# A change to a kernel

A Trainium2 kernel in Tile. Each change is traced through the code before it is run; then its result is given, and at the end why.

## The inputs

From the reference program:

~~~python
D_MODEL = 1024
BATCH = 1
SEQ = 256
DEPTH = 2
HEAD_DIM = 64
N_RWKV_HEADS = 8
D_RWKV = N_RWKV_HEADS * HEAD_DIM
N_DIFF_HEADS = 4
D_DIFF = N_DIFF_HEADS * 2 * HEAD_DIM
DECAY_LORA = 64
AAA_LORA = 64
GATE_LORA = 128
RWKV_COLS = 3 * D_RWKV + DECAY_LORA + AAA_LORA + GATE_LORA
AB_COLS = RWKV_COLS + 3 * D_DIFF
RWKV_GN_EPS = 64e-5
ROPE_THETA = 500000.0
ROPE_DIM = HEAD_DIM // 4
Q_BLOCK = 128
CHUNK = 128
GMLP_GROUPS = 8
D_GMLP = D_MODEL
D_FF = 2816
CONV_W = 3
N_AB = (DEPTH + 1) // 2
N_C = DEPTH // 2
DEEPNORM_ALPHA = (2 * DEPTH) ** 0.25
DEEPNORM_BETA = (8 * DEPTH) ** -0.25
GRID_W = 64
CTX_LEN = 256
EPS = 1e-6
NEG_BIG = -1e30
LB_FLOOR = 1e-30
N_BRANCH = 3
BRANCH_WIDTH = D_MODEL // 2
FOURIER_GROUPS = 4
FOURIER_WIDTH = BRANCH_WIDTH
FOURIER_GROUP_DIM = FOURIER_WIDTH // FOURIER_GROUPS
ATTN_HEADS = BRANCH_WIDTH // HEAD_DIM
ATTN_KV_HEADS = ATTN_HEADS // 4
ATTN_WIDTH = ATTN_HEADS * HEAD_DIM
KV_WIDTH = ATTN_KV_HEADS * HEAD_DIM
WINDOW = 128
BLOCK = 128
def setup_inputs(seed=0):
    out = dict(first_inputs(seed))
    for name, value in second_inputs(seed + 1).items():
        if name != "x":
            out[name + "_2"] = value
    return out
def setup_inputs(seed=0):
    import zlib
    import numpy as np
    out = dict(_drawn_inputs(seed))
    spreads = {}
    factors = {'ab_w2': 8.0,
     'ab_k_k': 8.0,
     'ab_k_a': 7.64,
     'ab_lnx_g': 7.168,
     'ab_lnx_b': 8.0,
     'ab_lam_q1': 4.671,
     'ab_lam_k1': 7.075,
     'ab_lam_q2': 4.602,
     'ab_lam_k2': 6.369,
     'ab_subln_g': 5.317,
     'c_b_in': 8.0,
     'c_ln_g': 6.485,
     'c_ln_b': 8.0,
     'c_b_s': 4.903,
     'ln1_b': 3.574,
     'ffn_conv_b': 8.0,
     'ln2_b': 3.637,
     'ctx_2': 3.973,
     'norm1_g_2': 8.0,
     'norm2_g_2': 4.62,
     'q_norm_g_2': 8.0,
     'k_norm_g_2': 8.0,
     'attn_sink_2': 8.0,
     'hgrn_lb_logits_2': 8.0,
     'hgrn_norm_g_2': 8.0}
    for name, (base, spread) in spreads.items():
        noise = np.random.default_rng([zlib.crc32(name.encode()), seed]).standard_normal(out[name].shape)
        drawn = base * np.exp(spread * noise) if base else spread * noise
        out[name] = __import__('jax').numpy.asarray(drawn.astype(out[name].dtype))
    for name, factor in factors.items():
        out[name] = (out[name] * factor).astype(out[name].dtype)
    return out
~~~

## The kernel

This version passes the check below. Parts that the changes do not touch are left out, as marked.

~~~python
import math
from contextlib import ExitStack
import numpy as np
import concourse.bass as bass
import concourse.tile as tile
from concourse import mybir
F32 = mybir.dt.float32
F32R = mybir.dt.float32r
U8 = mybir.dt.uint8
AF = mybir.ActivationFunctionType
ALU = mybir.AluOpType
AX = mybir.AxisListType
PSUM = bass.MemoryType.PSUM
D = 1024
S = 256
KC = D // 128
D_FF = 2816
FC = D_FF // 128
FF_GROUPS = ((0, 8), (8, 8), (16, 6))
ALPHA = math.sqrt(2.0)
NEG = -1e30
QPERM = (0, 4, 1, 5, 2, 6, 3, 7)
DECAY_C = -0.5 * math.exp(-0.5)
COLS = (
# ... lines 25 to 34 left out
COL_AT = {}
# ... lines 36 to 39 left out
NCOLS = _o
ROWS = [("lnx_g", 512), ("lnx_b", 512), ("subln", 128), ("lam", 256)]
ROWS2 = [("qn0", 64), ("qn1", 64), ("kn0", 64), ("kn1", 64), ("sink0", 8), ("sink1", 8)]
ROWS3 = [("c_b_v", 1024), ("c_b_s", 1024)]
def _offs(rows):
    at, o = {}, 0
    for n, c in rows:
        at[n] = (o, c)
        o += c
    return at, o
ROW_AT, NROWS = _offs(ROWS)
ROW2_AT, NROWS2 = _offs(ROWS2)
ROW3_AT, NROWS3 = _offs(ROWS3)
def _pack_b(w):
    k, n = w.shape
    return np.ascontiguousarray(
        w.reshape(k // 128, 128, n // 128, 128).transpose(2, 1, 0, 3)
    ).reshape(n // 128, 128, k)
def _pack_a(w):
    k, n = w.shape
    return np.ascontiguousarray(
        w.reshape(k // 512, 4, 128, n // 256, 256).transpose(3, 0, 2, 1, 4)
    ).reshape(n // 256 * (k // 512), 128, 1024)
def _pack_c(w):
    k, n = w.shape
    return np.ascontiguousarray(
        w.reshape(k // 256, 2, 128, n // 512, 512).transpose(3, 0, 2, 1, 4)
    ).reshape(n // 512 * (k // 256), 128, 1024)
def _col(v):
    return np.asarray(v).reshape(-1, 128).T
# ... lines 70 to 194 left out
class Kern:
    def __init__(self, tc, A, out, es, upto=None, dbg=None):
# ... lines 197 to 201 left out
        mk = lambda n, b, **k: es.enter_context(tc.tile_pool(name=n, bufs=b, **k))
# ... lines 203 to 211 left out
    def tt(self, out, a, b, op, eng=None):
        (eng or self.dve).tensor_tensor(out, a, b, op)
    def mul(self, out, a, b, eng=None):
        (eng or self.dve).tensor_tensor(out, a, b, ALU.mult)
    def add(self, out, a, b, eng=None):
        (eng or self.dve).tensor_tensor(out, a, b, ALU.add)
    def sub(self, out, a, b, eng=None):
        (eng or self.dve).tensor_tensor(out, a, b, ALU.subtract)
    def ts(self, out, a, s1, s2=None, op0=ALU.mult, op1=ALU.add, eng=None):
        if s2 is None:
            (eng or self.dve).tensor_scalar(out, a, s1, None, op0)
        else:
            (eng or self.dve).tensor_scalar(out, a, s1, s2, op0, op1)
    def stt(self, out, a, s, b, op0, op1):
        self.dve.scalar_tensor_tensor(out, a, s, b, op0, op1)
    def fn(self, out, a, f, bias=0.0, scale=1.0, **k):
        self.act.activation(out, a, f, bias=bias, scale=scale, **k)
    def psum(self, pool, name):
        return pool.tile([128, 512], F32, name=name, tag=pool.name if hasattr(pool, "name") else name)
    def pmm(self):
        return self.pm.tile([128, 512], F32, name="mm")
    def pss(self):
        return self.pS.tile([128, 512], F32, name="ss")
    def pst(self):
        return self.pT.tile([128, 512], F32, name="st")
    def psf(self):
        return self.pF.tile([128, 512], F32, name="sf")
    def col(self, name, i=0, n=1):
        o, c = COL_AT[name]
        return self.cols[:, o + i:o + i + n]
    def mm(self, out, lhsT, rhs, start=True, stop=True, **k):
        return self.pe.matmul(out, lhsT, rhs, start=start, stop=stop, **k)
    def run_after(self, first, calls):
        for call in calls:
            with self.tc.high_priority():
                nxt = call()
            self.tc.add_manual_dep(
                nxt.ins, first.ins.name,
                mybir.DependencyInfo(mybir.DependencyClass.NoSync, mybir.DependencyReason.DATA), reason="mm_run")
            first = nxt
    def mm_run(self, calls):
        self.run_after(self.mm(*calls[0][:3], **calls[0][3]),
                       [lambda c=c: self.mm(*c[:3], **c[3]) for c in calls[1:]])
    def tr(self, out, in_):
        p = in_.shape[0]
        return self.pe.transpose(out, in_, self.ident[:p, :p])
    def rsqrt(self, out, v, eps):
        if eps:
            self.pool.tensor_scalar(out, v, eps, None, ALU.add)
        self.pool.tensor_tensor(out, out, self.mhalf.to_broadcast(list(out.shape)), ALU.pow)
    def dump(self, name, ap):
        if name in self.dbg:
            self.nc.sync.dma_start(self.dbg[name], ap)
    def consts(self):
        nc, A, cp = self.nc, self.A, self.cp
        dq = nc.gpsimd
        def ld(name, src, shape, dt=F32, q=None):
            t = cp.tile(shape, dt, name=name)
            (q or dq).dma_start(t, src)
            return t
        self.cols = ld("cols", A["cols"], [128, NCOLS])
        self.ident = ld("ident", A["k_ident"], [128, 128])
# ... lines 274 to 276 left out
        self.mhalf = cp.tile([128, 1], F32, name="mhalf")
        self.pool.memset(self.mhalf, -0.5)
        self.ones = cp.tile([128, 128], F32, name="ones")
        self.pool.memset(self.ones, 1.0)
        self.q4 = ld("q4", A["k_q4"], [128, 1])
    def wload(self, ap, n=1024, pool=None, eng=None):
        raw = self.wr.tile([128, 1024], F32, name="wraw")
        self.nc.sync.dma_start(raw[:, :n], ap)
        hi = (pool or self.wh).tile([128, 1024], F32R, name="whi")
        lo = (pool or self.wl).tile([128, 1024], F32R, name="wlo")
        self.split(hi[:, :n], lo[:, :n], raw[:, :n], eng)
        return hi, lo
    def split(self, hi, lo, src, eng=None):
        self.act.copy(hi, src)
        self.sub(lo, src, hi.bitcast(F32), eng)
    def w_stat(self, out, hi, lo, xh, xl, nk, start=True, stop=True, k0=0):
        for k in range(nk):
            wh, wl = hi[:, k * 128:(k + 1) * 128], lo[:, k * 128:(k + 1) * 128]
            a, b = xh[:, k0 + k], xl[:, k0 + k]
            self.mm(out, wh, a, start=start and k == 0, stop=False)
            self.mm(out, wh, b, start=False, stop=False)
            self.mm(out, wl, a, start=False, stop=stop and k == nk - 1)
    def w_stat_steps(self, out, hi, lo, xh, xl, nk):
        for k in range(0, nk, 2):
            self.w_stat(out, hi[:, k * 128:], lo[:, k * 128:], xh, xl, 2, k == 0, k == nk - 2, k)
            yield
    def w_stat_k(self, items, xh, xl, nk=KC):
        for k in range(nk):
            for out, hi, lo, first in items:
                wh, wl = hi[:, k * 128:(k + 1) * 128], lo[:, k * 128:(k + 1) * 128]
                a, b = xh[:, k], xl[:, k]
                self.mm(out, wh, a, start=first and k == 0, stop=False, skip_group_check=True)
                self.mm(out, wh, b, start=False, stop=False, skip_group_check=True)
                self.mm(out, wl, a, start=False, stop=k == nk - 1, skip_group_check=True)
    def w_mov(self, outs, hi, lo, xh, xl, nk, ncol, toks, first, last, k0=0):
        for i, t in enumerate(toks):
            for k in range(nk):
                wh, wl = hi[:, k * ncol:(k + 1) * ncol], lo[:, k * ncol:(k + 1) * ncol]
                a, b = xh[:, k0 + k, t * 128:(t + 1) * 128], xl[:, k0 + k, t * 128:(t + 1) * 128]
                self.mm(outs[i], a, wh, start=first and i % 2 == 0 and k == 0, stop=False, skip_group_check=True)
                self.mm(outs[i], a, wl, start=False, stop=False, skip_group_check=True)
                self.mm(outs[i], b, wh, start=False, stop=last and k == nk - 1, skip_group_check=True)
    def w_wide(self, out, hi, lo, xh, xl, k0, t, first, last):
        for k in range(2):
            wh, wl = hi[:, k * 512:(k + 1) * 512], lo[:, k * 512:(k + 1) * 512]
            a, b = (x[:, k0 + k, t * 128:(t + 1) * 128] for x in (xh, xl))
            self.mm(out, a, wh, start=first and k == 0, stop=False)
            self.mm(out, a, wl, start=False, stop=False)
            self.mm(out, b, wh, start=False, stop=last and k == 1)
    def wide_gemm(self, w, cb, xh, xl):
        banks = [self.pmm(), self.pmm()]
        for kk in range(4):
            hi, lo = self.wload(w[cb * 4 + kk])
            for t in range(2):
                self.w_wide(banks[t], hi, lo, xh, xl, 2 * kk, t, kk == 0, kk == 3)
        return banks
    def nat_gemm(self, w, cb, xh, xl, toks, nh=2):
        banks = [self.pmm() for _ in range(len(toks) // 2)]
        outs = [banks[i // 2][:, (i % 2) * 256:(i % 2) * 256 + 256] for i in range(len(toks))]
        for h in range(nh):
            hi, lo = self.wload(w[cb * nh + h])
            self.w_mov(outs, hi, lo, xh, xl, 4, 256, toks, h == 0, h == nh - 1, k0=4 * h)
        return [b.rearrange("p (t c) -> p t c", t=2) for b in banks]
    def first_block(self):
        tc, nc, A = self.tc, self.nc, self.A
        with ExitStack() as es:
            mk = lambda n, b: es.enter_context(tc.tile_pool(name=n, bufs=b))
# ... lines 344 to 346 left out
            z = fz.tile([128, 2 * D], F32, name="z")
            xh = self.fx.tile([128, KC, S], F32R, name="xh")
            xl = self.fx.tile([128, KC, S], F32R, name="xl")
            with tc.tile_pool(name="xt", bufs=1) as xp:
                xraw = xp.tile([128, KC * S], F32, name="xraw")
# ... lines 352 to 361 left out
            yh, yl, late = self.mix0(xh, xl, head, fz.tile([128, 512], F32, name="y1"))
# ... lines 363 to 365 left out
            self.hw = self.hw_es.enter_context(tc.tile_pool(name="hw", bufs=2, side="right"))
# ... lines 367 to 371 left out
            with tc.tile_pool(name="gy", bufs=1) as yp:
# ... lines 373 to 380 left out
    def norm_rows(self, i):
        rows = self.lr.tile([128, 2, D], F32, name="lrow")
        self.nc.sync.dma_start(rows.rearrange("p a c -> p (a c)"),
                                 self.A["lnrows"][i:i + 1].partition_broadcast(128))
        return rows
# ... lines 386 to 402 left out
    def z_add(self, z, cb, t, ps, scale):
        zs = z[:, t * D + cb * 512:t * D + cb * 512 + 512]
        self.stt(zs, zs, scale, ps, ALU.mult, ALU.add)
    def layer_norm(self, z, nm, l, rows, final=None):
# ... lines 407 to 413 left out
        for t in range(2):
            st = lp.tile([128, 2, 6], F32, name=f"st{t}")
            mv = lp.tile([128, 2], F32, name=f"mv{t}")
            rs = lp.tile([128, 1], F32, name=f"rs{t}")
# ... lines 418 to 428 left out
        if not final:
            xh = self.fx.tile([128, KC, S], F32R, name="xh")
            xl = self.fx.tile([128, KC, S], F32R, name="xl")
        for k in range(KC):
# ... lines 433 to 438 left out
            xf = lp.tile([128, S], F32, name="xf", bufs=3)
# ... lines 440 to 453 left out
    def do_later(self, n):
        for _ in range(min(n, len(self.later))):
            self.later.pop(0)()
    def conv_ffn(self, l, xh, xl, z, hook):
        A = self.A
        with ExitStack() as es:
            mk = lambda n, b: es.enter_context(self.tc.tile_pool(name=n, bufs=b))
            hp, gp = mk("ffh", 2), mk("ffg", 2)
            for c0, n in FF_GROUPS:
                hh = hp.tile([128, 8, S], F32R, name="hh")
                hl = hp.tile([128, 8, S], F32R, name="hl")
                for cp in range(n // 2):
# ... lines 466 to 476 left out
                    gt = gp.tile([128, 2, S + 2], F32, name="gt")
                    self.pool.memset(gt[:, :, 0:2], 0.0)
                    self.act.copy(gt[:, :, 2:], banks[0].rearrange("p (j t) -> p j t", j=2))
                    cv = gp.tile([128, 2, S], F32, name="cv")
# ... lines 481 to 486 left out
                    th = gp.tile([128, 2, S], F32, name="th")
# ... lines 488 to 513 left out
    def gmlp(self, yp, xh, xl):
        A, nc = self.A, self.nc
        with ExitStack() as es:
            mk = lambda n, b: es.enter_context(self.tc.tile_pool(name=n, bufs=b))
            gp, rp, tp = mk("gm", 1), mk("gr", 1), mk("gt", 2)
            wst = gp.tile([128, 8, 128], F32, name="wst")
            nc.sync.dma_start(wst, A["w_s"].rearrange("p (g t) -> p g t", g=8))
            triu = gp.tile([128, 128], F32, name="triu")
            nc.sync.dma_start(triu, A["k_triu"])
            rows = gp.tile([128, NROWS3], F32, name="rows3")
            nc.sync.dma_start(rows, A["rows3"].partition_broadcast(128))
            bv, bs = rows[:, :1024], rows[:, 1024:].rearrange("p (g t) -> p g t", g=8)
            v = gp.tile([128, 2, D], F32, name="v")
            uT = gp.tile([128, KC, S], F32, name="uT")
# ... lines 528 to 534 left out
            st = rp.tile([128, 2, 2, 6], F32, name="st")
            mv = rp.tile([128, 2, 2], F32, name="mv")
            rs = rp.tile([128, 2], F32, name="rs")
# ... lines 538 to 559 left out
            yh = yp.tile([128, KC, S], F32R, name="yh")
            yl = yp.tile([128, KC, S], F32R, name="yl")
            def mix(kp):
                ps = self.pst()
                m = tp.tile([128, 2, 2, 128], F32, name="m")
# ... lines 565 to 584 left out
    def shift_mix(self, pool, bank, chunks, tag):
        n = len(chunks)
        pr = pool.tile([128, 2, S + 1], F32, name="pr")
        self.pool.memset(pr[:, :, 0:1], 0.0)
        self.act.copy(pr[:, :n, 1:], bank.rearrange("p (j t) -> p j t", j=2)[:, :n])
        d = pool.tile([128, 2, S], F32, name="d")
        self.sub(d[:, :n], pr[:, :n, 0:S], pr[:, :n, 1:])
        xs = pool.tile([128, 2, S], F32, name=tag)
        for j, c in enumerate(chunks):
            self.stt(xs[:, j], d[:, j], self.col("mu", c), pr[:, j, 1:], ALU.mult, ALU.add)
        return xs
    def mix0(self, xh, xl, head, y1):
        A, nc, tc = self.A, self.nc, self.tc
        with ExitStack() as es:
            mk = lambda n, b, e=es: e.enter_context(tc.tile_pool(name=n, bufs=b))
            wk = mk("wk", 1)
            rows = wk.tile([128, NROWS], F32, name="rows")
            row = lambda n: rows[:, ROW_AT[n][0]:ROW_AT[n][0] + ROW_AT[n][1]]
            wmask = wk.tile([128, 512], F32, name="wmask")
            wlev = wk.tile([128, 6, 64], F32, name="wlev")
            ident2 = wk.tile([128, 64], F32, name="ident2")
            rope = wk.tile([128, 2, 2, 8], F32, name="rope")
            reset = wk.tile([128, S], F32, name="reset")
            self.pool.memset(reset, 1.0)
            self.pool.memset(reset.rearrange("p (c t) -> p c t", t=64)[:, :, 0:1], 0.0)
            hc = wk.tile([128, 4, 4], F32, name="hc")
# ... lines 611 to 614 left out
            ar = wk.tile([128, 4, 2, 256], F32, name="ar")
            bt = wk.tile([128, 4, S], F32, name="bt")
            kt = wk.tile([128, 4, S], F32, name="kt")
            vn = wk.tile([128, 2, 512], F32, name="vn")
            bn = wk.tile([128, 2, 512], F32, name="bn")
            kn = wk.tile([128, 2, 512], F32, name="kn")
            gn = wk.tile([128, 2, 512], F32, name="gn")
            pend = wk.tile([128, 4, 4], F32, name="pend")
            bon = wk.tile([128, 2, 8], F32, name="bon")
            wr = A["w_rwkv"]
            def proj(chunks, tiles=(None, None)):
                ps = self.pmm()
                for j, c in enumerate(chunks):
                    hi, lo = tiles[j] or self.wload(wr[c])
                    self.w_stat(ps[:, j * 256:(j + 1) * 256], hi, lo, xh, xl, KC)
                return ps
            df = mk("df", 1)
            qT = df.tile([128, 4, S], F32, name="qT")
            kT = df.tile([128, 4, S], F32, name="kT")
            vd = df.tile([128, 2, 512], F32, name="vd")
            with ExitStack() as es2:
# ... lines 636 to 638 left out
                wlora = p1.tile([128, 512], F32, name="wlora")
                nc.sync.dma_start(wlora, A["w_lora"])
                wg2 = p1.tile([128, 512], F32, name="wg2")
                nc.sync.dma_start(wg2, A["w_g2"])
                xsl = self.shift_mix(p1, proj((12, 13), head), (12, 13), "xsl")
                lt = p1.tile([128, 2, S], F32, name="lt")
# ... lines 645 to 651 left out
                for j in range(4):
# ... lines 653 to 658 left out
                    thw = pp.tile([128, S], F32, name="thw")
                    tha = pp.tile([128, S], F32, name="tha")
# ... lines 661 to 663 left out
                    G = pp.tile([128, S], F32, name="G")
                    self.dve.tensor_tensor_scan(G, reset, thw, 0.0, ALU.mult, ALU.add)
                    P = pp.tile([128, 4, 65], F32, name="P")
                    self.pool.memset(P[:, :, 0:1], 1.0)
                    self.fn(P[:, :, 1:65], G.rearrange("p (c t) -> p c t", t=64), AF.Exp)
                    Pi = pp.tile([128, S], F32, name="Pi")
                    self.fn(Pi, G, AF.Exp, scale=-1.0)
                    self.pool.tensor_copy(pend[:, j], P[:, :, 64])
                    kk = pp.tile([128, S], F32, name="kk")
                    self.ts(kk, k, self.col("k_k", j))
                    sq = pp.tile([128, S], F32, name="sq")
# ... lines 675 to 678 left out
                    rk = pp.tile([128, 4], F32, name="rk")
                    self.ts(rk, ps[:, 0:4], 1e-24, op0=ALU.max)
                    self.rsqrt(rk, rk, 0.0)
                    rb = pp.tile([128, 4, 64], F32, name="rb")
# ... lines 683 to 738 left out
            self.yh = self.fx.tile([128, KC, S], F32R, name="xh")
            self.yl = self.fx.tile([128, KC, S], F32R, name="xl")
# ... lines 741 to 745 left out
    def wkv(self, es, side, ar, bt, kt, vn, bn, kn, gn, pend, bon, wmask, wlev, ident2, row, y1):
        mk = lambda n, b: es.enter_context(self.tc.tile_pool(name=n, bufs=b))
        mp, qp = mk("wm", 16), mk("wq", 1)
        inv = ExitStack()
        tp = inv.enter_context(self.tc.tile_pool(name="wt", bufs=2))
        ap_ = inv.enter_context(self.tc.tile_pool(name="wa", bufs=1))
        Ms = [[], []]
        Q = [[None, None], [None, None]]
# ... lines 754 to 758 left out
        def each(f):
            calls = [lambda i=i, e=e: f(i, e) for i in range(4) for e in es_]
            self.run_after(calls[0](), calls[1:])
        turn = 0
        for t, g in groups:
            m0 = ap_.tile([128, 4, 64], F32, name=f"m0{t}{g}")
            for jj, j in enumerate((2 * g, 2 * g + 1)):
# ... lines 766 to 771 left out
                for i, ps in enumerate(banks):
                    for e in es_:
                        self.act.copy(m0[e, 2 * jj + i], ps[e, e])
                    m = mp.tile([128, 3, 128], F32, name="M")
                    self.mul(m.rearrange("p a b -> p (a b)"), ps[:, 128:512], wmask[:, 128:512])
                    Ms[t].append(m)
            q = qp.tile([128, 4, 64], F32, name=f"Q{t}{g}")
# ... lines 779 to 781 left out
        for t, g in groups:
            pt_ = v4(self.pst())
            each(lambda i, e: self.mm(pt_[e, i], Q[t][g][e, i], self.ident[e, e]))
            T = ap_.tile([128, 4, 64], F32, name=f"T{t}{g}")
            self.act.copy(T, pt_)
            Ts[t][g] = T
        for lev in range(1, 6):
            for t, g in groups:
                q, T = Q[t][g], Ts[t][g]
                N = tp.tile([128, 4, 64], F32, name="N", bufs=3)
# ... lines 792 to 794 left out
                Z = tp.tile([128, 4, 64], F32, name="Z", bufs=3)
# ... lines 796 to 811 left out
        for t in range(2):
# ... lines 813 to 815 left out
            X0 = cp.tile([128, 512], F32, name="X0")
            self.act.copy(X0, ps)
            X0s.append(X0)
            Us.append(cp.tile([128, 512], F32, name="U"))
        states = []
        def step(t, c):
# ... lines 822 to 844 left out
            sn = cp.tile([128, 4, 64], F32, name="S", bufs=4)
# ... lines 846 to 852 left out
        def y_start(t):
            py = [self.pmm(), self.pmm()]
            for h in range(8):
                self.mm(py[h % 2][:, o64(h)], Ms[t][h][:, 2], vn[:, t, hv(h)], start=h < 2, stop=False,
                        skip_group_check=True)
            return py
        def y_mm(t, py):
            M, U = Ms[t], Us[t]
            for c in range(2):
                for h in range(8 if t or c else 0):
                    j, e = je(h)
                    self.mm(py[h % 2][64 * c:64 * c + 64, o64(h)], ar[e, j, t, 128 + 64 * c:192 + 64 * c],
                            states[2 * t + c - 1][e, j], start=False, stop=False, skip_group_check=True)
            for h in range(8):
                self.mm(py[h % 2][:, o64(h)], M[h][:, 0], U[:, hv(h)], start=False, stop=True, skip_group_check=True)
        def y_norm(t, py, y=None):
            if y is None:
                y = cp.tile([128, 512], F32, name="y", bufs=1)
            yv = y.rearrange("p (h v) -> p h v", h=8)
            b8 = lambda ap: ap.unsqueeze(2).to_broadcast([128, 8, 64])
            s8 = cp.tile([128, 8], F32, name="s8")
# ... lines 874 to 878 left out
            sq = cp.tile([128, 512], F32, name="sq")
# ... lines 880 to 901 left out
        py = y_start(0)
# ... lines 903 to 908 left out
        py = y_start(1)
# ... lines 910 to 914 left out
    def to_feat(self, y, c0, t):
        ps = self.pst()
        for i in range(4):
            self.tr(ps[:, i * 128:(i + 1) * 128], y[:, i * 128:(i + 1) * 128])
        pv = ps.rearrange("p (i t) -> p i t", i=4)
        h = self.yh[:, c0:c0 + 4, t * 128:(t + 1) * 128]
        self.act.copy(h, pv)
        self.sub(self.yl[:, c0:c0 + 4, t * 128:(t + 1) * 128], pv, h.bitcast(F32))
    def diff_proj(self, df, dq, xh, xl, rope, qT, kT, vd):
        A = self.A
        for i, dst in ((0, qT), (1, kT)):
            n = dq.tile([128, 2, 512], F32, name="qn")
# ... lines 927 to 933 left out
            tmp = dq.tile([128, 4, 2, 8, 8], F32, name="tmp")
# ... lines 935 to 949 left out
    def diff_attn(self, da, d1, qT, kT, vd, row):
        lr = row("lam").rearrange("p (i d) -> p i d", d=64)
        lam = d1.tile([128, 2], F32, name="lam")
        lt = d1.tile([128, 2, 64], F32, name="ltmp")
# ... lines 954 to 956 left out
        nlam = d1.tile([128, 1], F32, name="nlam")
# ... lines 958 to 960 left out
        sg = d1.tile([128, 128], F32, name="sg")
        self.ts(sg, row("subln"), (1.0 - lam_init) * math.sqrt(128.0))
        def scores(t, h):
            nk = 128 * (t + 1)
            pv = [self.pmm(), self.pmm()]
            mx = da.tile([128, 2], F32, name="mx")
# ... lines 967 to 975 left out
            sm = da.tile([128, 2], F32, name="sm")
            E = da.tile([128, 2, S], F32, name="E")
# ... lines 978 to 981 left out
            at = da.tile([128, S], F32, name="at")
# ... lines 983 to 985 left out
        def values(t, h, at, po):
            nk = 128 * (t + 1)
            pt = self.pst()
            for k in range(t + 1):
                self.tr(pt[:, k * 128:(k + 1) * 128], at[:, k * 128:(k + 1) * 128])
            aT = da.tile([128, S], F32, name="aT")
            self.act.copy(aT[:, :nk], pt[:, :nk])
            for k in range(t + 1):
                self.mm(po[:, h * 128:(h + 1) * 128], aT[:, k * 128:(k + 1) * 128],
                        vd[:, k, h * 128:(h + 1) * 128], start=k == 0, stop=k == t)
        def finish(t, po):
            o = da.tile([128, 4, 128], F32, name="o", bufs=1)
            ss = da.tile([128, 4], F32, name="ssq")
            for h in range(4):
                self.fn(o[:, h], po[:, h * 128:(h + 1) * 128], AF.Square, accum_out=ss[:, h:h + 1])
            self.rsqrt(ss, ss, 128 * 1e-5)
            self.mul(o, po.rearrange("p (h d) -> p h d", h=4), ss.unsqueeze(2).to_broadcast([128, 4, 128]))
            self.mul(o, o, sg.unsqueeze(1).to_broadcast([128, 4, 128]))
            self.dump(f"yd{t}", o)
            return lambda: self.to_feat(o.rearrange("p h d -> p (h d)"), 4, t)
# ... lines 1006 to 1022 left out
    def modulation_setup(self):
        cp = self.cp
        c2 = cp.tile([128, KC, 2], F32, name="c2")
        t2 = cp.tile([128, KC, 2], F32, name="t2")
        self.pool.tensor_copy(c2[:, :, 0], self.col("c", 0, 8))
        self.pool.tensor_copy(c2[:, :, 1], self.col("c_ctx", 0, 8))
        self.fn(t2, c2, AF.Tanh, scale=0.5)
        self.ts(t2, t2, 0.5, 0.5)
        self.cs = cp.tile([128, KC, 32], F32, name="cs")
        self.pool.memset(self.cs, 0.0)
        self.mul(self.cs[:, :, 0:2], c2, t2)
        self.modT = [cp.tile([128, 48, 2], F32, name=f"mod{l}") for l in (0, 1)]
    def fill(self, n):
        while n and self.fillers:
            try:
                next(self.fillers[0])
                n -= 1
            except StopIteration:
                self.fillers.pop(0)
    def modulation(self, l, quads):
        for qd in quads:
            ps = self.psf()
            for k in range(KC):
                raws = []
                for i in range(2):
                    raw = self.wr.tile([128, 1024], F32, name="wraw")
# ... lines 1049 to 1055 left out
            m4 = self.wr.tile([128, 1024], F32, name="wraw")[:, :512]
# ... lines 1057 to 1066 left out
    def second_setup(self):
        A, nc = self.A, self.nc
        mk = lambda n, b: self.es.enter_context(self.tc.tile_pool(name=n, bufs=b, side="right"))
        cp = mk("c2", 1)
        self.X = cp.tile([128, KC, 2 * S], F32, name="X")
        self.hh = cp.tile([128, KC, 2 * S], F32R, name="hh2")
        self.hl = cp.tile([128, KC, 2 * S], F32R, name="hl2")
        def ld(name, src, shape, dt=F32):
            t = cp.tile(shape, dt, name=name)
            nc.sync.dma_start(t, src)
            return t
# ... lines 1078 to 1083 left out
        self.hmask = cp.tile([128, 7, 128], U8, name="hmask")
        with self.tc.tile_pool(name="hm", bufs=1, side="right") as hp:
            hm = hp.tile([128, 7, 128], F32, name="hm")
# ... lines 1087 to 1089 left out
        self.g1 = cp.tile([128, 2, KC, 2], F32, name="g1")
# ... lines 1091 to 1096 left out
    def lower_bounds(self, cp):
        l0, l1 = self.col("lb0", 0, 8), self.col("lb1", 0, 8)
        e = cp.tile([128, 2, 8], F32, name="lbe")
        m = cp.tile([128, 8], F32, name="lbm")
# ... lines 1101 to 1106 left out
        p = cp.tile([128, 2, 8], F32, name="lbp")
        self.mul(p, e, m.unsqueeze(1).to_broadcast([128, 2, 8]))
        lb = cp.tile([128, 2, 8], F32, name="lb")
# ... lines 1110 to 1112 left out
        co = cp.tile([128, 4, 2, 8], F32, name="lbc")
# ... lines 1114 to 1120 left out
    def norm_pool(self):
        return self.tc.tile_pool(name="an", bufs=2, side="right")
    def ss_new(self):
        self.ssb, self.ssq, self.ss_open = self.pst(), [], set()
    def ss_chunk(self, ap, k, s):
        sl = slice(s * S, s * S + S)
        sq = ap.tile([128, S], F32, name=f"sq{s}", bufs=4)
# ... lines 1128 to 1138 left out
    def norm_half(self, ap, l, n, s):
        mod, o, sl = self.modT[l], 24 * (n - 1), slice(s * S, s * S + S)
        A = ap.tile([128, KC], F32, name="A")
        self.stt(A, mod[:, o + 8:o + 16, s], 1.0, self.col(f"n{n}g{l}", 0, 8), ALU.add, ALU.mult)
        part = ap.tile([128, S], F32, name="v")
# ... lines 1144 to 1147 left out
        rs = ap.tile([128, 2], F32, name="rs")
# ... lines 1149 to 1151 left out
        for t in range(2):
            dg = ap.tile([128, 128], F32, name="dg")
            self.ts(dg, self.ident, rs[:, t:t + 1])
            self.mm(bc[:, t * 128:(t + 1) * 128], self.ones, dg)
        for k in range(KC):
            v = ap.tile([128, S], F32, name="v")
            f = ap.tile([128, S], F32, name="f")
# ... lines 1159 to 1168 left out
    def head_gemm(self, banks, tiles, T, x_first=True):
        halves = range(T // S) if x_first else reversed(range(T // S))
        for s in halves:
            sl = slice(s * S, s * S + S)
            self.w_stat_k([(b[:, sl], hi, lo, True) for b, (hi, lo) in zip(banks, tiles)],
                          self.hh[:, :, sl], self.hl[:, :, sl])
    def head_load(self, w):
        self.head_es = ExitStack()
        pool = self.head_es.enter_context(self.tc.tile_pool(name="hw", bufs=2, side="right"))
        return lambda: [self.wload(w[c], pool=pool if c < 2 else None) for c in range(3)]
    def res_chunks(self, l, m, T, w, xh, xl, gate, norm=None, head=None, out=None):
        halves = [slice(s * S, s * S + S) for s in range(T // S)]
        tail = 3 if norm and T > S else 0
        def res(c, ps, s):
            sl = halves[s]
            self.stt(self.X[:, c, sl], ps[:, sl], gate(c, s), self.X[:, c, sl], ALU.mult, ALU.add)
            if norm:
                self.ss_chunk(ap, c, s)
            if out and c in (3, 6, 7):
                self.store(out, *{3: (0, 4), 6: (4, 3), 7: (7, 1)}[c])
        with ExitStack() as es:
# ... lines 1190 to 1210 left out
            for s in range(len(halves)):
                sl = halves[s]
                for c, (hi, lo), ps in todo:
                    self.w_stat(ps[:, sl], hi, lo, xh[:, :, sl], xl[:, :, sl], KC)
# ... lines 1215 to 1219 left out
    def layer(self, l, head=None):
        tc, A = self.tc, self.A
        T = 2 * S if l == 0 else S
        ns, nt = T // S, T // 128
        self.ts(self.g1[:, l], self.modT[l][:, 16:24], 0.5)
        mk = lambda e, n, b, **k: e.enter_context(tc.tile_pool(name=n, bufs=b, **k))
        hh, hl = self.hh, self.hl
        with ExitStack() as es:
# ... lines 1228 to 1230 left out
            brA = [bp.tile([128, 4, T], F32R, name=f"brA{p}") for p in "hl"]
            es4 = ExitStack()
            vp = mk(es4, "vp", 1)
            brB = [vp.tile([128, 4, T], F32R, name=f"brB{p}") for p in "hl"]
            vn = vp.tile([128, 4, 512], F32, name="vn")
# ... lines 1236 to 1239 left out
            with ExitStack() as es1:
                right = mk(es1, "fo1", 1, side="right"), mk(es1, "fob", 2, side="right")
                with ExitStack() as es2:
# ... lines 1243 to 1249 left out
                    for t in range(4):
                        for _ in range(ns):
                            next(fo)
                        next(at)
                    next(fo, None)
                    es1.close()
                    acc = mk(es3, "acc", 1, side="right").tile([128, KC, T], F32, name="acc")
                    side = self.merge(l, 0, T, brA, acc, tgp)
                    steps = 0
                    for _ in at:
                        for _ in range(2 // ns):
                            next(side, None)
                        steps += 1
# ... lines 1263 to 1266 left out
            brA = [bp.tile([128, 4, T], F32R, name=f"brA{p}") for p in "hl"]
# ... lines 1268 to 1271 left out
            mx = [mp.tile([128, KC, T], F32R, name=f"m{p}") for p in "hl"]
# ... lines 1273 to 1277 left out
        with ExitStack() as es:
            up, rp = mk(es, "ff", 2), mk(es, "fr", 2)
            for g in range(4):
                uh = up.tile([128, KC, T], F32R, name="uh")
                ul = up.tile([128, KC, T], F32R, name="ul")
                def act(c, ps):
                    r = rp.tile([128, T], F32, name="r")
                    q = rp.tile([128, T], F32, name="q", bufs=1)
                    self.fn(r, ps[:, :T], AF.Relu)
                    self.mul(q, r, r)
                    self.fn(uh[:, c], r, AF.Square)
                    self.sub(ul[:, c], q, uh[:, c].bitcast(F32))
# ... lines 1290 to 1297 left out
                for c in range(c0, KC):
# ... lines 1299 to 1301 left out
                    act(c, ps)
                last = g == 3 and l == 0
                tiles = self.res_chunks(l, 5, T, A[f"w_ff2{l}"][g * 8:g * 8 + 8], uh, ul,
                                        lambda c, s: self.modT[l][:, 40 + c, s:s + 1],
                                        *(((1, 1), self.head_load(A["w_gate1"])) if last else ()),
                                        out=mk(es, "ot", 2) if g == 3 and l == 1 else None)
        return tiles
    def gates_head(self, l, T, tgp, tiles):
        banks = [self.pmm() for _ in range(3)]
        self.head_gemm(banks, tiles, T, l == 1)
        self.first_gates = []
        for b in banks:
            tg = tgp.tile([128, T], F32, name="tg")
            self.fn(tg, b[:, :T], AF.Tanh, scale=0.5)
            self.first_gates.append(tg)
    def attention(self, l, T, es, br):
        A, nt, tc = self.A, T // 128, self.tc
        hh, hl = self.hh, self.hl
        row = lambda n: self.rows2[:, ROW2_AT[n][0]:ROW2_AT[n][0] + ROW2_AT[n][1]]
        mk = lambda n, b: es.enter_context(tc.tile_pool(name=n, bufs=b))
        a1, ab = mk("at1", 1), mk("atb", 2)
        gq = a1.tile([128, 2, 64], F32, name="gq")
        self.ts(gq[:, 0], row(f"qn{l}"), 0.125 * 8.0)
        self.ts(gq[:, 1], row(f"kn{l}"), 8.0)
        va = a1.tile([128, 4, 128], F32, name="va")
        CS = a1.tile([128, 2, 2, 2, 64], F32, name="CS")
        sw = gq.rearrange("p i (a b d) -> p i a b d", a=2, b=2)
        for i in range(2):
            g2 = gq[:, i].unsqueeze(1).to_broadcast([128, 2, 64])
            self.mul(CS[:, i, 0], self.rope2[:, 0], g2)
            for t in range(2):
# ... lines 1333 to 1336 left out
        qk = a1.tile([128, 4, 640], F32, name="qk")
# ... lines 1338 to 1341 left out
        for cb in range(2):
            for s, ps in enumerate(self.nat_gemm(A[f"w_q{l}"], cb, hh, hl, tuple(range(nt)))):
                self.act.copy(qk[:, 2 * s:2 * s + 2, cb * 256:(cb + 1) * 256], ps)
        yield
        qT = a1.tile([128, 4, T], F32, name="qT")
        kT = a1.tile([128, 512], F32, name="kT")
        pk = self.pss()
        for t in range(4):
            o = 0 if t < nt else 8
            src = qk[:, t, o * 64:].rearrange("p (h d) -> p h d", d=64)
            n = 10 - o
            sq = ab.tile([128, 4 * S], F32, name=f"PT{t % 2}", bufs=1)[:, 0:640].rearrange("p (h d) -> p h d", d=64)
            ss = ab.tile([128, 10], F32, name="ssq")
            self.fn(sq[:, :n], src, AF.Square)
            self.dve.tensor_reduce(ss[:, :n], sq[:, :n], AX.X, ALU.add)
            self.rsqrt(ss[:, :n], ss[:, :n], 64e-6)
            self.mul(src, src, ss[:, :n].unsqueeze(2).to_broadcast([128, n, 64]))
            for i, (h0, h1) in enumerate(((0, 8), (8, 10))):
                if h0 < o:
# ... lines 1361 to 1363 left out
                if t >= 2:
                    self.mul(u, u, gq[:, i].unsqueeze(1).to_broadcast([128, nh, 64]))
                    continue
                w = sq[:, h0:h1]
                bc = lambda ap: ap.unsqueeze(1).to_broadcast([128, nh, 64])
                u5 = u.rearrange("p h (a b d) -> p h a b d", a=2, b=2)
                w5 = w.rearrange("p h (a b d) -> p h a b d", a=2, b=2)
# ... lines 1371 to 1374 left out
                self.add(u, u, w)
            if t < nt:
                ps = self.pst()
                for j in range(4):
# ... lines 1379 to 1385 left out
        for s in range(T // S):
            kc = range(4) if s == 0 else range(2, 4)
            k0 = kc[0] * 128
            nk = 512 - k0
            for j in range(4):
                PT = [ab.tile([128, 4, S], F32, name=f"PT{e}", bufs=1) for e in range(2)]
                for qt in range(2):
                    banks = [self.pss(), self.pss()]
                    calls = []
                    for e in (1, 0):
                        r = slice(64 * e, 64 * e + 64)
                        q = qT[r, j, s * S + qt * 128:s * S + qt * 128 + 128]
                        calls.append((banks[e][:, :nk], q, kT[r, k0:], dict(start=True, stop=s == 1)))
                    self.mm_run(calls)
                    for e, ps in enumerate(banks):
                        if s == 0:
                            c = (1 - qt) * 128
                            self.mm(ps[:, c:c + 128], self.ident, self.causal if qt == 0 else self.lower,
                                    start=False, stop=True)
                        m = ab.tile([128, 4], F32, name="m")
                        sk = sink[:, 2 * j + e:2 * j + e + 1]
                        self.dve.tensor_reduce(m[:, 0:1], ps[:, :nk], AX.X, ALU.max)
                        self.ts(m[:, 0:1], m[:, 0:1], sk, -1.0, ALU.max, ALU.mult)
                        E = ab.tile([128, 512], F32, name="E")
                        self.fn(E[:, :nk], ps[:, :nk], AF.Exp, bias=m[:, 0:1], accum_out=m[:, 1:2])
                        self.fn(m[:, 2:3], sk, AF.Exp, bias=m[:, 0:1])
                        self.add(m[:, 1:2], m[:, 1:2], m[:, 2:3])
                        self.dve.reciprocal(m[:, 3:4], m[:, 1:2])
                        self.ts(E[:, :nk], E[:, :nk], m[:, 3:4])
                        pt = self.pst()
                        for i, k in enumerate(kc):
                            self.tr(pt[:, i * 128:(i + 1) * 128], E[:, i * 128:(i + 1) * 128])
                        dst = PT[e][:, kc[0]:, qt * 128:(qt + 1) * 128]
                        src = pt[:, :nk].rearrange("p (k q) -> p k q", q=128)
                        if e == 0:
                            self.act.copy(dst, src)
                        else:
                            self.dve.tensor_copy(dst, src)
                        if qt + e < 2:
                            yield
                po = self.pst()
                calls = []
                for k in kc:
                    for e in (1, 0):
                        r = slice(64 * e, 64 * e + 64)
                        calls.append((po[r, 0:S], va[:, k, r], PT[e][:, k], dict(start=k == kc[0], stop=k == 3)))
                self.mm_run(calls)
                sl = slice(s * S, s * S + S)
                self.act.copy(br[0][:, j, sl], po[:, 0:S])
                self.sub(br[1][:, j, sl], po[:, 0:S], br[0][:, j, sl].bitcast(F32))
                yield
    def fourier(self, l, T, f1, fb, br):
        A, nt = self.A, T // 128
        a = f1.tile([128, nt, 512], F32, name="a")
        for cb in range(2):
            for s, ps in enumerate(self.nat_gemm(A[f"w_four{l}"], cb, self.hh, self.hl, tuple(range(nt)))):
                self.act.copy(a[:, 2 * s:2 * s + 2, cb * 256:(cb + 1) * 256], ps)
        yield
        for s in range(T // S):
            for g in range(4):
# ... lines 1446 to 1449 left out
                pc = fb.tile([128, S], F32, name="pc")
# ... lines 1451 to 1454 left out
                w = fb.tile([128, 127], F32, name="w")
                self.act.copy(w, ps[:, 256:383])
                y = fb.tile([128, S], F32, name="y")
                self.dve.tensor_copy(y[:, 0:129:128], ps[:, 0:129:128])
                self.sub(y[:, 1:128], ps[:, 1:128], w)
                self.add(y[:, 129:256][:, ::-1], ps[:, 1:128], w)
                sl = slice(s * S, s * S + S)
                self.split(br[0][:, g, sl], br[1][:, g, sl], y)
                yield
    def hgrn(self, l, T, es, br, vn, side):
        A, nt, ns = self.A, T // 128, T // S
        hh, hl = self.hh, self.hl
        xt = (hh[:, :, :T], hl[:, :, :T])
        mk = lambda n, b: es.enter_context(self.tc.tile_pool(name=n, bufs=b))
        h1, hb = mk("h1", 1), mk("hb", 1)
        def parity(tl, s, o, n, B):
            return bass.AP(tl.tensor, tl.offset + s * 2 * S + o,
                           [list(tl.ap[0]), [2 * B, n // (2 * B)], [S + B, 2], [1, B]])
        hg = h1.tile([128, 1], F32, name="hg")
        self.ts(hg, self.col(f"hg{l}"), 0.5 * math.sqrt(128.0))
        sv = lambda ap: ap.rearrange("p (s t) -> p s t", t=S)
        def project(h, o):
            new = lambda n, shape, b=2 if l else 1: hb.tile(shape, F32, name=n, bufs=b)
            F, KT = new("F", [128, 2, 512]), new("KT", [128, 2, 2, S])
            for d in range(2):
# ... lines 1480 to 1482 left out
                th = hb.tile([128, 512], F32, name="th", bufs=2)
# ... lines 1484 to 1486 left out
                self.ts(KT[:, :, d], sv(th), co(2), co(3))
            QT, q2, ks = new("QT", [128, ns, 2, S]), new("q2", [128, T]), new("ks", [128, T])
            hi, lo = self.wload(A[f"w_h{l}"][3 * h + 2])
            ps = self.pmm()
            yield from self.w_stat_steps(ps[:, :T], hi, lo, *xt, KC)
            th = hb.tile([128, 512], F32, name="th", bufs=2)
            self.fn(th[:, :T], ps[:, :T], AF.Tanh, scale=0.5)
            self.stt(q2, th[:, :T], 1.0, ps[:, :T], ALU.add, ALU.mult)
            self.add(sv(ks), KT[:, :ns, 0], KT[:, :ns, 1], self.pool)
            for d in range(2):
                self.mul(QT[:, :, 1 - d], sv(q2), sv(F[:, d, :T]))
            sg = new("sg", [128, T], 2)
            hi, lo = self.wload(A[f"w_gh{l}"][h])
# ... lines 1500 to 1502 left out
            self.stt(sg, sg, 1.0, ps[:, :T], ALU.add, ALU.mult)
            o.extend((F, KT, QT, q2, ks, sg))
        def ahead(n):
            for _ in range(n):
                next(work, None)
        cur = []
        work = project(0, cur)
        for h in range(4):
            for _ in work:
                pass
            F, KT, QT, q2, ks, sg = cur
            cur = []
            work = project(h + 1, cur) if h < 3 else iter(())
            At = hb.tile([128, nt, 128], F32, name="At")
            Ax = hb.tile([128, ns, 2, 128], F32, name="Ax")
            tk = lambda t: slice(t * 128, t * 128 + 128)
            ps = self.pss()
            pv = ps.rearrange("p (t c) -> p t c", c=128)[:, :nt]
            for t in range(nt):
                self.mm(pv[:, t], ks[:, tk(t)], q2[:, tk(t)])
            self.mul(At, pv, self.ident.unsqueeze(1).to_broadcast([128, nt, 128]))
            Ft = F
            for lev in range(8):
                B = 1 << lev
# ... lines 1527 to 1529 left out
                if lev < 7:
                    Fn = hb.tile([128, 2, 2 * n], F32, name=f"F{n}")
                    self.mul(Fn.rearrange("p d (s n) -> p d s n", s=2), fv[:, :, :, :, 0], fv[:, :, :, :, 1], self.pool)
                    Ft = Fn
                for s in range(2):
                    if s < ns:
                        ps = self.pss()
                        pv = ps[:, 0:S].rearrange("p (t c) -> p t c", c=128)
                        if lev < 7:
                            kc = hb.tile([128, S], F32, name="kc", bufs=2)
                            self.act.copy(kc.rearrange("p (n two b) -> p n two b", two=2, b=B), parity(KT, s, 0, S, B))
                            for t in range(2):
                                self.mm(pv[:, t], kc[:, t * 128:(t + 1) * 128], parity(QT, s, t * 128, 128, B))
                        else:
                            for c in range(2):
                                self.mm(pv[:, c], KT[:, s, c, c * 128:c * 128 + 128],
                                        QT[:, s, 1 - c, 128 - c * 128:256 - c * 128])
                    m = S // B
                    for K, c in ((KT, 0), (QT, 1))[:2 if s < ns else 1]:
                        kv = parity(K, s, 0, S, B)
                        o = s * m + 1 + c * 2 * m
                        f = bass.AP(Fc.tensor, Fc.offset + o, [list(Fc.ap[0]), [2, n], [-2 * m - 1 if c else 2 * m - 1, 2]])
                        self.mul(kv, kv, f.unsqueeze(3).to_broadcast(list(kv.shape)), self.pool if s >= ns else None)
                    if s < ns and lev < 7:
                        self.dve.copy_predicated(
                            At[:, 2 * s:2 * s + 2], self.hmask[:, lev].unsqueeze(1).to_broadcast([128, 2, 128]), pv)
                    elif s < ns:
                        self.act.copy(Ax[:, s], pv)
                    if l:
                        next(work, None)
                    if s and lev in (1, 3, 5, 6, 7):
                        self.fill(1)
                    else:
# ... lines 1563 to 1566 left out
            kn = hb.tile([128, 4, 128], F32, name="kn")
            self.act.copy(kn, ps.rearrange("p (i k) -> p i k", i=4))
            hv = slice(h * 128, h * 128 + 128)
            ps = self.pst()
            for d in range(2):
# ... lines 1572 to 1574 left out
            st = hb.tile([128, 2, 128], F32, name="st")
            self.act.copy(st, ps[:, 0:256].rearrange("p (d v) -> p d v", d=2))
            po = self.pst()
            for t in range(nt):
                s, i = t // 2, t % 2
                o = po[:, t * 128:(t + 1) * 128]
                self.mm(o, At[:, t], vn[:, t, hv], start=True, stop=False)
                self.mm(o, Ax[:, s, 1 - i], vn[:, 2 * s + 1 - i, hv], start=False, stop=s == 1)
                if s == 0:
                    for d in range(2):
                        self.mm(o, QT[:, 0, 1 - d, i * 128:i * 128 + 128], st[:, d], start=False, stop=d == 1)
            on = q2.rearrange("p (t v) -> p t v", t=nt)
            ss = hb.tile([128, 4], F32, name="ss4")
            pv = po.rearrange("p (t c) -> p t c", c=128)[:, :nt]
            for t in range(nt):
                self.fn(on[:, t], pv[:, t], AF.Square, accum_out=ss[:, t:t + 1])
            self.rsqrt(ss[:, :nt], ss[:, :nt], 512e-6)
            ahead(4)
            self.mul(on, pv, ss[:, :nt].unsqueeze(2).to_broadcast([128, nt, 128]))
            ps = self.pst()
            for t in range(nt):
                self.tr(ps[:, t * 128:(t + 1) * 128], on[:, t])
            self.stt(sg, ps[:, :T], hg, sg, ALU.mult, ALU.mult)
# ... lines 1598 to 1600 left out
    def merge(self, l, n, T, br, acc, tgp, mx=None):
        A = self.A
        for c in range(KC):
            if n == 0 and c < len(self.first_gates):
                tg = self.first_gates[c]
            else:
# ... lines 1607 to 1609 left out
                tg = tgp.tile([128, T], F32, name="tg")
# ... lines 1611 to 1623 left out
    def store(self, op, k0, n):
        o = op.tile([128, 2, 512], F32, name="o")[:, :, :n * 128]
        for t in range(2):
            ps = self.pst()
            for k in range(n):
                self.tr(ps[:, k * 128:(k + 1) * 128], self.X[:, k0 + k, t * 128:(t + 1) * 128])
            if t:
                self.act.copy(o[:, t], ps[:, :n * 128])
            else:
                self.dve.tensor_copy(o[:, t], ps[:, :n * 128])
        self.nc.sync.dma_start(
            self.out[0].rearrange("(t p) c -> p t c", p=128)[:, :, k0 * 128:(k0 + n) * 128], o)
    def second_block(self):
        head = None
        for l in range(2):
            if l:
                self.fill(-1)
            head = self.layer(l, head)
            self.dump(f"xl{l}", self.X[:, :, 0:S])
            if self.upto == f"layer{l}":
                return
    def run(self):
        self.first_block()
        self.dump("X", self.X[:, :, 0:S])
        self.second_block()
def build(tc, A, out, upto=None, dbg=None):
    with ExitStack() as es:
        k = Kern(tc, A, out, es, upto, dbg)
        k.run()
def kernel(**inputs):
    import concourse.bacc as bacc
    from concourse.bass_utils import run_bass_kernel_spmd
    arrays = _pack(inputs)
    nc = bacc.Bacc("TRN2", target_bir_lowering=False, num_devices=1)
    A = {n: nc.dram_tensor("in_" + n, a.shape, mybir.dt.from_np(a.dtype), kind="ExternalInput").ap()
         for n, a in arrays.items()}
    out = nc.dram_tensor("out_0", (1, S, D), F32, kind="ExternalOutput").ap()
    with tile.TileContext(nc) as tc:
        build(tc, A, out)
    r = run_bass_kernel_spmd(nc, [{"in_" + n: a for n, a in arrays.items()}], core_ids=[0])
    return r.results[0]["out_0"]
~~~

## The check

Each version is built for the chip and then run in the instruction-level simulator with its race detector on. The run must end, and the outputs must be finite and agree with the reference within bounds. A version can fail by a data race, a semaphore race, a deadlock, NaN or inf, wrong values, a read of memory that it has not written, or a refusal by the build. The simulator fills memory that was never written with NaN and refuses most reads of bytes that still belong to an earlier tile. Tile gives a tile its slot at its first write; tiles of one tag take their slots in the order in which the code first writes them, while other ready work may be reordered; a deadlock over slots is found when the kernel is built.

## Change 1, to the kernel above

~~~diff
--- before.py
+++ after.py
@@ -1519,7 +1519,8 @@
             ps = self.pss()
             pv = ps.rearrange("p (t c) -> p t c", c=128)[:, :nt]
             for t in range(nt):
-                self.mm(pv[:, t], ks[:, tk(t)], q2[:, tk(t)])
+                self.mm_run([(pv[32 * i:32 * i + 32, t, 32 * i:32 * i + 32], ks[:, t * 128 + 32 * i:t * 128 + 32 * i + 32],
+                              q2[:, t * 128 + 32 * i:t * 128 + 32 * i + 32], {}) for i in range(4)])
             self.mul(At, pv, self.ident.unsqueeze(1).to_broadcast([128, nt, 128]))
             Ft = F
             for lev in range(8):
@@ -1538,7 +1539,10 @@
                         if lev < 7:
                             kc = hb.tile([128, S], F32, name="kc", bufs=2)
                             self.act.copy(kc.rearrange("p (n two b) -> p n two b", two=2, b=B), parity(KT, s, 0, S, B))
-                            for t in range(2):
+                            if lev < 6:
+                                self.mm_run([(pv[o % 128:o % 128 + 64, o // 128, o % 128:o % 128 + 64],
+                                              kc[:, o:o + 64], parity(QT, s, o, 64, B), {}) for o in range(0, S, 64)])
+                            for t in range(2 if lev == 6 else 0):
                                 self.mm(pv[:, t], kc[:, t * 128:(t + 1) * 128], parity(QT, s, t * 128, 128, B))
                         else:
                             for c in range(2):
~~~

### Trace

1. The diff, both hunks in `hgrn`.
- Hunk 1: one [128,128] matmul per `t` into `pv[:, t]` (tag "ss", pool `pS`) becomes an `mm_run` of four [32,32] diagonal blocks, with K=128. The reader `self.mul(At, pv, ident…)` is unchanged.
- Hunk 2: for `lev < 6`, two [128,128] matmuls become an `mm_run` of four [64,64] diagonal blocks in a fresh "ss" tile. `lev == 6` keeps the old loop. The reader `copy_predicated(At[:, 2s:2s+2], hmask, pv)` is unchanged.
- No new pools, tags or SBUF space. `mm_run` adds NoSync order edges on TensorE.

2. Hunk 1 by hand. `ps = self.pss()` is [128,512] fp32, one bank. Layer 0 has T=512, nt=4; layer 1 has T=256, nt=2.
- t=0, i=0: partitions 0:32, columns 0:32, lhsT `ks[:, 0:32]`, rhs `q2[:, 0:32]`.
- t=0, i=1: partitions 32:64, columns 32:64.
- t=2, i=2: partitions 64:96, columns 320:352, tokens 320:352.
- t=3, i=3: partitions 96:128, columns 480:512, tokens 480:512, inside `ks` [128,T].
All slices are in bounds, and M=32 matches the output partitions.

3. Are the operands legal? The Trainium skill, "TensorE: Matmul & The Clock Gate", states that the tile position follows the operands' start partitions, at 0/32/64/96. Inputs start at partition 0 and outputs at 32i, so these are column tiles of a single row tile. The printed passing code uses output starts 0 and 64 (`po[r, 0:S]`); starts 32 and 96 are not in the printed lines. The page allows them, and also notes that one weight bus quadrant is unsupported. A builder refusal of start 96 cannot be decided from the printed lines.

4. Do the start flags damage anything? Each call has `{}`, so `start=True, stop=True`. The Trainium skill, "PSUM — Partial Sum Buffer", states that a first matmul clears written-bits, not data, over bank × written quadrants. Every block is a single-matmul group that overwrites, so nothing accumulates and earlier blocks keep their data. The same page says column tiles may share a bank on disjoint partitions, and the conflict concerns row tiles. All writes here use rows 0:128, so there is no bank conflict.

5. Who writes the bytes that `self.mul(At, pv, self.ident…)` reads? It reads `pv`, which covers 128 partitions × nt × 128 columns. Per `t`, the writes cover 4 × 32 × 32 = 4096 of 16384 elements. Partition 0, column 32 of `t=0` is written by no matmul of this tile: i=0 covers columns 0:32, and i=1 covers only partitions 32:64. No memset stands between `ps = self.pss()` and the multiply. Those bytes were either never written or were written under an earlier "ss" tile, for example the attention `banks = [self.pss(), self.pss()]` or `pk`. The zero in `ident` does not help, because `tensor_tensor` reads every element first. The simulator refuses most reads of bytes that still belong to an earlier tile. If any bytes were never written, they would be NaN.

6. Which of the two occurs? `attention` runs its score loop earlier in `layer` and writes `banks[e][:, :nk]` with nk=512 for s=0, on all 128 partitions. That fills both live "ss" banks completely. The buffer count of `pS` and the call to `hgrn` are left out. On the printed lines the slot is a reused one holding an earlier tile's data, so the read is refused at l=0, h=0.

7. Hunk 2 by hand, with `pv` = `ps[:, 0:256]` as [128,2,128].
- o=0: partitions 0:64, t=0, columns 0:64.
- o=64: partitions 64:128, t=0, columns 64:128.
- o=128: partitions 0:64, t=1, columns 0:64.
- o=192: partitions 64:128, t=1, columns 64:128.
`parity(QT, s, o, 64, B)` has count `64 // (2*B)`: 32 at lev 0, 4 at lev 3, 1 at lev 5 (B=32). Each gives 64 elements. At lev 6 the count would be 0, and `lev < 6` excludes that case. Level `lev` pairs tokens within blocks of 2B ≤ 64, so the wanted entries lie in the written blocks; the contents of `hmask` are left out.

8. `copy_predicated` still takes the whole `pv` as its source, and half of it (partitions 0:64, columns 64:128, and the mirror) is unwritten in this tile. This is a second stale read, later in program order than step 5.

9. Ordering. The dependency tracking makes the readers wait on the matmuls. The `mm_run` edges chain forward only, within one engine, and no slot is acquired inside them beyond the first write, so no cycle arises.

10. Weighing. The diagonal values are correct, and neither a race nor a deadlock was found. The first certain fault is `self.mul(At, pv, …)` reading off-diagonal PSUM bytes that this tile never wrote. The read in step 8 ranks second. A build refusal over output start 96 is possible but unsupported by the printed lines. The forecast is a refused read of another tile's data.

Verdict before the run: it reads memory that it has not written, or goes out of bounds (chance of passing: 7 in 100).

### Result

The version read memory that it had not written, or went out of bounds.

~~~text
RuntimeError: Attempt to read data for psum tensor ss_10399 (id: 420) accessed memory that's potentially conflicting with
  - ss_9699 (line 234, 
~~~

## Trying a fix

Step 5 found it, and step 8 names the same slip in `copy_predicated`. The message's `ss_10399` (id 420) is the partly written tile being read; `ss_9699`, with line 234, is the earlier tile, and the text is cut there. Both readers must take only written blocks, over a zeroed `At`.

~~~diff
--- before.py
+++ after.py
@@ -1522,5 +1522,7 @@
                 self.mm_run([(pv[32 * i:32 * i + 32, t, 32 * i:32 * i + 32], ks[:, t * 128 + 32 * i:t * 128 + 32 * i + 32],
                               q2[:, t * 128 + 32 * i:t * 128 + 32 * i + 32], {}) for i in range(4)])
-            self.mul(At, pv, self.ident.unsqueeze(1).to_broadcast([128, nt, 128]))
+            self.pool.memset(At, 0.0)
+            for db in [slice(32 * i, 32 * i + 32) for i in range(4)]:
+                self.mul(At[db, :, db], pv[db, :, db], self.ident[db, db].unsqueeze(1).to_broadcast([32, nt, 32]))
             Ft = F
             for lev in range(8):
@@ -1556,6 +1558,9 @@
                         self.mul(kv, kv, f.unsqueeze(3).to_broadcast(list(kv.shape)), self.pool if s >= ns else None)
                     if s < ns and lev < 7:
-                        self.dve.copy_predicated(
-                            At[:, 2 * s:2 * s + 2], self.hmask[:, lev].unsqueeze(1).to_broadcast([128, 2, 128]), pv)
+                        nb = 64 if lev < 6 else 128
+                        for db in [slice(b0, b0 + nb) for b0 in range(0, 128, nb)]:
+                            self.dve.copy_predicated(
+                                At[db, 2 * s:2 * s + 2, db],
+                                self.hmask[db, lev, db].unsqueeze(1).to_broadcast([nb, 2, nb]), pv[db, :, db])
                     elif s < ns:
                         self.act.copy(Ax[:, s], pv)
~~~

Every PSUM element that the multiplies and `copy_predicated` read now has a matmul in the same tile, and the memset supplies the zeros that the off-diagonal products gave. Level 6 still reads its full matmuls. No tile is added. The remaining risks are a refusal of the strided `copy_predicated` views and a mask entry outside the 64-wide blocks below level 6, which the pairing by 2B makes unlikely. A pass is expected. Chance of passing: 87 in 100.

The patched version passed the check.

The run confirms that the builder and the simulator accept the block reads at both readers; it was not run on a chip. The patch cures the fault and keeps all the narrowed matmuls. It gives up the single multiply and the single predicated copy below level 6, and adds a memset of `At`. Neither hunk was tested alone. The forecast rests the mask's contents on a guess at left-out lines, as its "unlikely" admits.

## Why change 1 failed

The rule comes from the check: most reads of bytes that still belong to an earlier tile are refused, this multiply's too, whatever it then does with the values. The message names no instruction; the multiply is likely the reader, being first in program order. In the original kernel the full [128,128] matmuls wrote every byte that it and `copy_predicated` read.

Likely only the checker objects (not run on a chip): the Trainium skill, "PSUM — Partial Sum Buffer", states that unwritten bytes keep their old data and stay readable, and finite leftovers times the zeros of `ident` give zero. The predicated copy keeps its leftovers out of `At` only where the left-out mask marks no entry outside the written blocks.

The trace in hindsight. Step 5 decided it, and it holds. Step 6 inferred a reused slot although the buffer count of `pS` and the `hgrn` call are left out; the message settles that it was reused, without showing which code wrote the earlier tile. Step 3's doubt is settled for the builder and the simulator: the patched version keeps output starts 32 and 96 and passed. Step 7 rested on the left-out `hmask`; the pass agrees with it. Step 8's second stale read has no message of its own, but the patched version narrows that read as well.

To carry over. When a full-tile matmul into PSUM is cut to diagonal blocks, compare the written partitions × columns with every reader of that tile. A multiply by an identity still reads the whole source operand. Count a predicated copy the same way, though no run here tested that reader alone.
